# A change to a kernel

A Trainium2 kernel in Tile for eight cores. Each change is traced through the code before it is run; then its result is given, and at the end why.

## The inputs

From the reference program:

~~~python
D_MODEL = 1024
BATCH = 1
SEQ = 1024
DEPTH = 1
ML_H = 4
ML_HD = D_MODEL // 8
ML_W = ML_H * ML_HD
ML_CONV = 4
ML_CHUNK = 64
ATT_H = 8
ATT_KV = 2
ATT_HD = 64
ATT_W = ATT_H * ATT_HD
WINDOW = 128
ATT_BLOCK = WINDOW
ROPE_THETA = 10000.0
MIX_W = ML_W + ATT_W
IN_COLS = 4 * ML_W + 2 * ML_H + ATT_W + 2 * ATT_KV * ATT_HD
D_FF = 2816
FFN_CONV = 3
N_MOD = 6
RMS_EPS = 1e-6
kernel_name = "hybrid_mlstm_swa_convffn_layer"
_drawn_inputs = setup_float32
def setup_float32(seed: int = 0) -> dict:
    key = jax.random.key(0)
    ks = jax.random.split(key, 24)
    f32 = jnp.float32
    nrm = lambda k, shp, s: jax.random.normal(k, shp, f32) * s
    gain = lambda k, shp: 1.0 + 0.05 * jax.random.normal(k, shp, f32)
    L = DEPTH
    f_bias = jnp.linspace(3.0, 6.0, ML_H, dtype=f32)[None, :] + nrm(ks[7], (L, ML_H), 0.1)
    return {
        "x": nrm(ks[0], (BATCH, SEQ, D_MODEL), 1.0),
        "c": nrm(ks[1], (BATCH, D_MODEL), 1.0),
        "w_ada": nrm(ks[2], (L, D_MODEL, N_MOD * D_MODEL), 0.5 * D_MODEL ** -0.5),
        "b_ada": nrm(ks[3], (L, N_MOD * D_MODEL), 0.02),
        "pre_mix_g": gain(ks[4], (L, D_MODEL)),
        "w_in": nrm(ks[5], (L, D_MODEL, IN_COLS), D_MODEL ** -0.5),
        "ml_conv_w": nrm(ks[6], (L, ML_CONV, 2 * ML_W), ML_CONV ** -0.5),
        "ml_conv_b": nrm(ks[8], (L, 2 * ML_W), 0.02),
        "ml_i_b": nrm(ks[9], (L, ML_H), 0.1),
        "ml_f_b": f_bias,
        "ml_norm_g": gain(ks[10], (L, ML_H, ML_HD)),
        "attn_sinks": nrm(ks[11], (L, ATT_H), 1.0),
        "attn_norm_g": gain(ks[12], (L, ATT_W)),
        "w_out": nrm(ks[13], (L, MIX_W, D_MODEL), MIX_W ** -0.5),
        "post_mix_g": gain(ks[14], (L, D_MODEL)),
        "pre_ffn_g": gain(ks[15], (L, D_MODEL)),
        "w_up": nrm(ks[16], (L, D_MODEL, 2 * D_FF), D_MODEL ** -0.5),
        "ffn_conv_w": nrm(ks[17], (L, FFN_CONV, 2 * D_FF), FFN_CONV ** -0.5),
        "ffn_conv_b": nrm(ks[18], (L, 2 * D_FF), 0.02),
        "w_down": nrm(ks[19], (L, D_FF, D_MODEL), D_FF ** -0.5),
        "post_ffn_g": gain(ks[20], (L, D_MODEL)),
    }
def setup_float32(seed=0):
    import zlib
    import numpy as np
    out = dict(_drawn_inputs(seed))
    spreads = {}
    factors = {'pre_mix_g': 3.941,
     'ml_conv_b': 64.0,
     'ml_i_b': 200.0,
     'ml_norm_g': 7.908,
     'attn_sinks': 22.9,
     'attn_norm_g': 4.366,
     'post_mix_g': 4.058,
     'pre_ffn_g': 2.942,
     'ffn_conv_b': 7.449,
     'post_ffn_g': 4.208}
    for name, (base, spread) in spreads.items():
        noise = np.random.default_rng([zlib.crc32(name.encode()), seed]).standard_normal(out[name].shape)
        drawn = base * np.exp(spread * noise) if base else spread * noise
        out[name] = __import__('jax').numpy.asarray(drawn.astype(out[name].dtype))
    for name, factor in factors.items():
        out[name] = (out[name] * factor).astype(out[name].dtype)
    return out
def setup_inputs():
    return {k: jnp.asarray(v).astype(jnp.bfloat16) for k, v in setup_float32(0).items()}
~~~

## The kernel

This version passes the check below. Parts that the changes do not touch are left out, as marked.

~~~python
import math
import numpy as np
import ml_dtypes
import concourse.bass as bass
from concourse import mybir
from concourse.replica_groups import get_dma_mask_from_physical, logical_to_physical_core_id
BF = mybir.dt.bfloat16
F32 = mybir.dt.float32
I32 = mybir.dt.int32
ET = mybir.EngineType
OP = mybir.AluOpType
AF = mybir.ActivationFunctionType
AX = mybir.AxisListType
NEG = -1e30
EPS = 1e-6
LN_S = math.log(0.25 / math.sqrt(128.0))
def input_shard_spec():
    return {
        "w_down": (None, "hbm", None),
        "w_ada": (None, ("core_a", "core_b", "hbm"), None),
        "c": (None, ("core_a", "core_b", "hbm")),
    }
# ... lines 23 to 52 left out
def _peer(arm, r):
    ph = logical_to_physical_core_id(arm.logical - arm.logical % 8 + r, 0)
    me = int(arm) % 128
    return dict(pid=ph % 8, routing_id=arm.pa.rid, dma_engine_mask=get_dma_mask_from_physical(me, ph))
def _from(arm, r):
    ph = logical_to_physical_core_id(arm.logical - arm.logical % 8 + r, 0)
    return bin(get_dma_mask_from_physical(ph, int(arm) % 128)).count("1")
def kernel(tc, ins, outs):
# ... lines 61 to 65 left out
    V, S, G, T = nc.vector, nc.scalar, nc.gpsimd, nc.tensor
    dep = mybir.DependencyInfo(mybir.DependencyClass.Sync, mybir.DependencyReason.DATA)
    def x2d(n):
        a = ins[n]
        return a.rearrange("o a b -> (o a) b")
    with tc.sbuf_pool(name="sb", bufs=1) as sb, tc.psum_pool(name="ps", bufs=1) as ps:
        def st(shape, dt, name, tag=None):
            return sb.tile(shape, dt, name=name, tag=tag or name)
        def pt(shape=(128, 512), dt=F32, tag="b", bufs=4, name="pb"):
            return ps.tile(list(shape), dt, name=name, tag=tag, bufs=bufs)
        def rsqrt(y, x, bias, scale=1.0):
            t = sb.tile([128, 4], F32, name="lt", tag="lt", bufs=2)[:, 0:x.shape[1]]
            S.activation(t, x, AF.Ln, bias=bias, scale=scale)
            S.activation(y, t, AF.Exp, scale=-0.5)
# ... lines 80 to 105 left out
        hxo = st([128, 8, 132], BF, "hxo")
        vaug = st([128, 4, 129], BF, "vaug")
        va = st([128, 2, 2, 65], BF, "va")
        Sx, Sc, Ae, rst = (st([128, 4, 8], F32, n) for n in ("Sx", "Sc", "Ae", "rst"))
# ... lines 110 to 113 left out
        V.memset(hxo[:, :, 130:132], 0.0)
        V.memset(vaug[:, :, 128:129], 1.0)
        V.memset(va[:, :, :, 64:65], 1.0)
        V.memset(Sx[:], 0.0)
# ... lines 118 to 120 left out
        def ld(t, src, eng=None):
            return (eng or nc.sync).dma_start(out=t, in_=src)
        with tc.manual_schedule(engines={ET.PE, ET.Activation, ET.DVE, ET.Pool, ET.SP}), \
# ... lines 124 to 127 left out
            A_ = nc.scalar
# ... lines 129 to 164 left out
            def bulk(t, src):
                d = ld(t, src)
                if len(chain) >= 3:
                    tc.add_manual_dep(d.ins, chain[-3].ins.name, dep, reason="pace")
                chain.append(d)
            wi = {}
            def load_wi(nm, lo, n):
                t = st([128, 8, n], BF, "wi_" + nm)
                wi[nm] = t
                for i in range(n // 256):
                    bulk(t[:, :, i * 256:(i + 1) * 256], win[:, :, lo + i * 256:lo + (i + 1) * 256])
            def load_main():
                load_wi("v", 1024, 512)
                for d in chain:
                    tc.add_manual_dep(d.ins, m1mm.ins.name, dep, reason="pace")
                ld(kt[:, 0:148], d_kt[bass.ds(pid * 128, 128), 0:148])
                load_wi("k", 512, 512)
                ld(kt[:, 148:532], d_kt[bass.ds(pid * 128, 128), 148:532])
                load_wi("kv", 2568, 256)
                load_wi("a", 2056, 512)
                load_wi("q", 0, 512)
            def load_main2():
                load_wi("o", 1536, 512)
                n0 = len(chain)
                for i in range(2):
                    bulk(wa2[:, i * 2048:(i + 1) * 2048], wada[:, 2048 + i * 2048:4096 + i * 2048])
                for m in smc:
                    tc.add_manual_dep(chain[n0 - 1].ins, m.ins.name, dep, reason="pace")
                for i in (2, 3, 0, 1):
                    bulk(wo[:, 2 * i:2 * i + 2, :], wov[:, 2 * i:2 * i + 2, :])
# ... lines 195 to 199 left out
            def load_wu(j, tag):
                n = 256 if j < 5 else 128
                t = st([128, 8, 2, n], BF, f"wu{j}", tag)
                wu[j] = t
                for gv in range(2):
                    bulk(t[:, :, gv, :], wupv[:, :, bass.ds(cc_ * 1408 + gv * 2816 + j * 256, n)])
            wd = {}
            wdv = x2d("w_down").rearrange("(k p) n -> p k n", p=128)
            def load_wd(j, tag):
                n = 4 if j < 2 else 3
                t = st([128, 4, 1024], BF, f"wd{j}", tag)
                wd[j] = t
                for i in range(0, n, 2):
                    m = min(n, i + 2)
                    bulk(t[:, i:m, :], wdv[:, 4 * j + i:4 * j + m, :])
            pw = pt(tag="y")
            def fill(t, n):
                for _ in range(n):
                    T.matmul(t, warm[:, 0:128], warm[:], start=True, stop=True)
            def warmup(n):
                fill(pw[:], n)
# ... lines 221 to 246 left out
            xsh = st([128, 1024], BF, "xsh", "S2d")
            S.activation(junk[:], xo[:], AF.Square, accum_out=ssx[:, 1:2])
            rsqrt(rx[:, 1:2], ssx[:, 1:2], epsc[:], 1.0 / 1024)
            S.activation(junk[:], xh[:], AF.Square, accum_out=ssx[:, 0:1])
            pca = pt(dt=BF, shape=(128, 1024), tag="y")
            T.transpose(pca[:, 0:56], crA[:], ident[0:56, 0:56])
# ... lines 253 to 255 left out
            V.tensor_scalar_mul(xso[:], xo[:], rx[:, 1:2])
            rsqrt(rx[:, 0:1], ssx[:, 0:1], epsc[:], 1.0 / 1024)
            dq = st([128, 32, 128], BF, "dq", "S8")
            def build_dq(tiles, eng):
                for i in tiles:
                    for tap in range(4):
                        c_ = tap * 8 + i
                        if eng is G:
                            G.tensor_tensor(dq[:, c_, :], ident, ccol[:, c_:c_ + 1].to_broadcast([128, 128]), OP.mult)
                        else:
                            V.tensor_scalar_mul(dq[:, c_, :], ident, ccol[:, c_:c_ + 1])
            AB1 = st([128, 16], F32, "AB1")
            V.tensor_reduce(AB1[:], mod1[:].rearrange("p r f -> p f r"), AX.X, OP.add)
            V.tensor_tensor(AB1[:], AB1[:], cA[:, 8:24], OP.add)
            V.scalar_tensor_tensor(AB1[:, 8:16], AB1[:, 8:16], 1.0, cA[:, 0:8], OP.add, OP.mult)
            phs = []
            def x_t(xs_):
                for k4 in range(2):
                    ph = pt(dt=BF, shape=(128, 1024))
                    for kk in range(4):
                        k = 4 * k4 + kk
                        T.transpose(ph[:, kk * 128:(kk + 1) * 128], xs_[:, k * 128:(k + 1) * 128], ident)
                    phs.append(ph)
# ... lines 279 to 285 left out
            def h_evac(own):
                for kk in range(4):
                    for k4 in range(2):
                        k = 4 * k4 + kk
                        dst = hT[:, k, own * 128:own * 128 + 128]
                        src = phs[(0 if own else 2) + k4][:, kk * 128:(kk + 1) * 128]
                        if k4 == 0:
                            V.tensor_scalar(dst, src, AB1[:, 8 + k:9 + k], AB1[:, k:k + 1], OP.mult, OP.add)
                        else:
                            S.activation(dst, src, AF.Identity, bias=AB1[:, k:k + 1], scale=AB1[:, 8 + k:9 + k])
# ... lines 296 to 313 left out
            V.scalar_tensor_tensor(fr[:], fr[:], 0.0, ge[:], OP.min, OP.subtract)
            V.tensor_tensor_scan(Fr[:], fr[:], zr[:], 0.0, OP.add, OP.add)
            V.tensor_scalar_add(ir[:], pgs[0][0:4, 0:128], bfc_[:, 0:1])
            V.tensor_tensor(ar[:], ir[:], Fr[:], OP.subtract)
# ... lines 318 to 321 left out
            def qk_proj(base, jps=(0, 1)):
                for jp in jps:
                    pu = pt(shape=(128, 2, 256))
                    for jj in range(2):
                        qk_mm(base, jp, jj, pu)
                    qk_cp(base, jp, pu)
            def qk_mm(base, jp, jj, pu):
                j = 2 * jp + jj
                for k in range(8):
                    T.matmul(pu[:, jj, 0:131], wi["q" if base == 0 else "k"][:, k, j * 128:(j + 1) * 128], hT[:, k, 125:256], start=k == 0, stop=k == 7)
            def qk_cp(base, jp, pu):
                i = base + 2 * jp
                (S.copy if jp == (base == 0) else V.tensor_copy)(wie[:, i:i + 2, 0:131], pu[:, :, 0:131])
            def qk_conv(base, mm_only=False):
                pq_ = pt(shape=(128, 4, 128))
                for j in range(4):
                    i = base + j
                    T.matmul(pq_[:, j, :], crow[:], ident[:, 32 + i:33 + i].to_broadcast([128, 128]), start=True, stop=False)
                    for tap in range(4):
                        T.matmul(pq_[:, j, :], dq[:, tap * 8 + i, :], wie[:, i, tap:tap + 128], start=False, stop=tap == 3)
                if mm_only:
                    return pq_
                qk_silu(base, pq_)
            thq = []
            def qk_silu(base, pq_, both=True):
                th = sb.tile([128, 4, 128], F32, name="th", tag="rp1", bufs=1)
                S.activation(th[:], pq_[:], AF.Tanh, scale=0.5)
                if both:
                    V.scalar_tensor_tensor(qkT[:, base:base + 4, :], th[:], 1.0, pq_[:], OP.add, OP.mult)
                else:
                    thq.append(th)
            def gate_cols():
                pT_ = pt(tag="y")
                id4 = identf[0:4, 0:4]
                T.matmul(pT_[:, 12:16], Mr[:, 127:128].to_broadcast([4, 128]), id4, start=True, stop=True)
                T.matmul(pT_[:, 16:20], Fr[:, 127:128].to_broadcast([4, 128]), id4, start=True, stop=True)
                T.transpose(pT_[:, 0:4], ar[:], id4)
                T.transpose(pT_[:, 4:8], Mr[:], id4)
                T.transpose(pT_[:, 8:12], Fr[:], id4)
                return pT_
# ... lines 362 to 365 left out
            qk_proj(4)
            S.copy(vaug[:, :, 0:128], pv[:].rearrange("p (h d) -> p h d", h=4))
            pq4 = qk_conv(4, True)
            pT_ = gate_cols()
            T.transpose(pT_[:, 256:512].bitcast(BF)[:, 0:24], crC[:], ident[0:24, 0:24])
            GC = st([128, 20], F32, "GC")
# ... lines 372 to 381 left out
            V.tensor_tensor(al, ar[:], ah, OP.subtract)
            V.tensor_tensor(wv[:], vaug[:], wsb[:].unsqueeze(2).to_broadcast([128, 4, 129]), OP.mult)
            qk_silu(4, pq4)
            V.tensor_copy(cC[:], pT_[:, 256:512].bitcast(BF)[:, 0:24])
            pkv = pt(shape=(128, 2, 256))
            def kv_proj(i):
                for k in range(8):
                    T.matmul(pkv[:, i, :], hT[:, k, i * 128:(i + 1) * 128], wi["kv"][:, k, :], start=k == 0, stop=k == 7)
            kv_proj(0)
            kv_proj(1)
            S.copy(va[:, :, :, 0:64], pkv[:, :, 128:256].rearrange("p t (h d) -> p t h d", h=2))
            ktok = st([128, 512], BF, "ktok")
            pk = pt(dt=BF, shape=(128, 1024), tag="y")
            for h in range(4):
                T.transpose(pk[:, h * 128:(h + 1) * 128], qkT[:, 4 + h, :], ident)
            S.copy(ktok[:], pk[:, 0:512])
            def q_proj():
                pq = pt()
                for k in range(8):
                    T.matmul(pq[:, 0:256], hT[:, k, 128:256], wi["a"][:, k, len(pqs) * 256:(len(pqs) + 1) * 256], start=k == 0, stop=k == 7)
                pqs.append(pq)
# ... lines 403 to 405 left out
            for i in range(2):
                pC = pt(shape=(128, 2, 256), tag="y")
                for hh in range(2):
                    h = 2 * i + hh
                    T.matmul(pC[:, hh, 0:129], ktok[:, h * 128:(h + 1) * 128], wv[:, h, :], start=True, stop=True)
                smc.append(S.copy(stm[:, i * 258:(i + 1) * 258].rearrange("p (h d) -> p h d", h=2), pC[:, :, 0:129]))
            load_main2()
            frow = st([88, 128], BF, "frow")
            fcw = x2d("ffn_conv_w")
            def load_frow():
                for tap in range(3):
                    for gv in range(2):
                        i = (tap * 2 + gv) * 11
                        ld(frow[i:i + 11, :], fcw[tap:tap + 1, bass.ds(ccg * 1408 + gv * 2816, 1408)].rearrange("o (k p) -> (o k) p", p=128), G)
                for gv in range(2):
                    i = 66 + gv * 11
                    ld(frow[i:i + 11, :], ins["ffn_conv_b"][:, bass.ds(ccg * 1408 + gv * 2816, 1408)].rearrange("o (k p) -> (o k) p", p=128), G)
# ... lines 423 to 436 left out
            t1 = sb.tile([128, 2, 2, 64], F32, name="rp1", tag="rp1", bufs=1)
            t2 = sb.tile([128, 2, 2, 64], F32, name="rp2", tag="rp2", bufs=1)
# ... lines 439 to 442 left out
            V.tensor_tensor(t2[:, :, :, 32:64], ksrc[:, :, :, 0:32], rb(96, 32), OP.mult)
            V.tensor_tensor(kr[:], t1[:], t2[:], OP.add)
            for g in range(2):
                if g:
                    q_proj()
                pq = pqs[g]
                t1 = sb.tile([128, 4, 64], F32, name="rq1", tag=f"rq1{g}", bufs=1)
                t2 = sb.tile([128, 4, 64], F32, name="rq2", tag=f"rq2{g}", bufs=1)
# ... lines 451 to 454 left out
                V.tensor_tensor(t2[:, :, 32:64], qsrc[:, :, 0:32], rq(96, 32), OP.mult)
                V.tensor_tensor(qr[:, :, g, :], t1[:], t2[:], OP.add)
            kaT = st([128, 256], BF, "kaT")
            qaT = st([128, 4, 128], BF, "qaT")
            ptk = pt(dt=BF, shape=(128, 1024), tag="y")
            for i in range(2):
                T.transpose(ptk[:, i * 128:(i + 1) * 128], kr[:, i, :, :].rearrange("p g d -> p (g d)"), ident)
            S.copy(kaT[:], ptk[:, 0:256])
            psc = {}
            def masks():
                for p in range(2):
                    for g in range(2):
                        pb = pt(shape=(128, 2, 256), tag="y")
                        psc[p, g] = pb
                        T.matmul(pb[:], ident, am[:].unsqueeze(1).to_broadcast([128, 2, 256]), start=True, stop=False)
            masks()
            pu0 = pt(shape=(128, 2, 256))
            qk_mm(0, 0, 0, pu0)
            ptq = pt(dt=BF, shape=(128, 1024), tag="b")
            for i in range(4):
                T.transpose(ptq[:, i * 128:(i + 1) * 128], qr[:, i, :, :].rearrange("p g d -> p (g d)"), ident)
            qk_mm(0, 0, 1, pu0)
            S.copy(qaT[:], ptq[:, 0:512].rearrange("p (i t) -> p i t", i=4))
            nsk = st([128, 2, 4], F32, "nsk")
            V.tensor_scalar_mul(nsk[:], sink[:].rearrange("p (g i) -> p g i", g=2), -1.0)
            mx, nm, esk = (st([128, 2, 4], F32, n) for n in ("mx", "nm", "esk"))
            pr = st([128, 2, 4, 256], BF, "pr", "S4b")
            for (p, g), pb in psc.items():
                for ii in range(2):
                    T.matmul(pb[:, ii, :], qaT[64 * g:64 * g + 64, 2 * p + ii, :], kaT[64 * g:64 * g + 64, :], start=False, stop=ii == 1)
            qk_cp(0, 0, pu0)
            pu1 = pt(shape=(128, 2, 256))
            for jj in range(2):
                qk_mm(0, 1, jj, pu1)
            sAF = stall[:, :, 516:532].bitcast(F32).rearrange("p j f -> p f j")
            Ax = st([128, 4, 8], F32, "Ax")
            Mp = st([128, 4], F32, "Mp")
            flat = lambda t: t[:].rearrange("p h j -> p (h j)")
            for p in range(2):
                c2 = slice(2 * p, 2 * p + 2)
                for g in range(2):
                    V.reduce_max(mx[:, g, c2], psc[p, g][:], AX.X)
                    if (p, g) == (1, 1):
                        V.tensor_tensor(Sx[:, :, 0:7], sAF[:, 4:8, :], pc[:, 2:9].unsqueeze(1).to_broadcast([128, 4, 7]), OP.mult)
                    V.scalar_tensor_tensor(nm[:, g, c2], mx[:, g, c2], -0.125, nsk[:, g, c2], OP.mult, OP.min)
            V.tensor_tensor_scan(flat(Sc), flat(rst), flat(Sx), 0.0, OP.mult, OP.add)
            V.tensor_tensor(Ae[:, :, 0:7], sAF[:, 0:4, :], pc[:, 10:17].unsqueeze(1).to_broadcast([128, 4, 7]), OP.add)
            V.tensor_tensor(Ax[:], Ae[:], Sc[:], OP.add)
            V.reduce_max(Mp[:], Ax[:], AX.X)
            for p in range(2):
                for g in range(2):
                    for ii in range(2):
                        i = 2 * p + ii
                        S.activation(pr[:, g, i, :], psc[p, g][:, ii, :], AF.Exp, bias=nm[:, g, i:i + 1], scale=0.125)
                    if (p, g) == (0, 0):
                        S.copy(wie[:, 2:4, 0:131], pu1[:, :, 0:131])
            pm2 = pt()
            pq_ = qk_conv(0, True)
            pTs = st([128, 4, 2, 2, 128], BF, "pTs", "wi_kv")
            load_wu(0, None)
            load_wd(0, "wi_k")
            load_wu(1, None)
            load_wu(2, None)
            V.tensor_tensor(Ax[:], Ax[:], Mp[:].unsqueeze(2).to_broadcast([128, 4, 8]), OP.subtract)
            Axb = st([128, 4, 8], BF, "Axb")
            S.activation(Axb[:], Ax[:], AF.Exp)
            qs = {}
            def carry_i(j, eng):
                q_ = sb.tile([128, 4, 128], BF, name="qs", tag="qs", bufs=7)
                eng.tensor_tensor(q_[:], ident.unsqueeze(1).to_broadcast([128, 4, 128]), Axb[:, :, j:j + 1].to_broadcast([128, 4, 128]), OP.mult)
                qs[j] = q_
            def p_t(i, en):
                pp = pt(dt=BF, shape=(128, 1024), tag="y")
                for g in range(2):
                    for kb in range(2):
                        T.transpose(pp[:, (g * 2 + kb) * 128:(g * 2 + kb + 1) * 128], pr[:, g, i, kb * 128:(kb + 1) * 128], ident)
                if i == 1:
                    T.transpose(pp[:, 512:600], frow[:], ident[0:88, 0:88])
                (S.copy if en is S else V.tensor_copy)(pTs[:, i, :, :, :].rearrange("p g k t -> p (g k t)"), pp[:, 0:512])
                return pp
            for j in (0, 1):
                carry_i(j, G)
            p_t(0, V)
            pfr = p_t(1, V)
            fcol = st([128, 88], F32, "fcol")
            em2 = st([128, 4], F32, "em2")
            Mt = st([128, 4], F32, "Mt")
            V.tensor_tensor(Mt[:], MF[:, 0:4], Mp[:], OP.max)
            V.tensor_copy(fcol[:], pfr[:, 512:600])
            V.scalar_tensor_tensor(em2[:], MF[:, 4:8], -1.0, Mt[:], OP.mult, OP.subtract)
            V.tensor_scalar_min(em2[:], em2[:], 40.0)
            V.tensor_tensor(esk[:], nm[:], nsk[:], OP.subtract)
            qk_silu(0, pq_, False)
            po = pt()
            def o_mm(ks):
                for k in ks:
                    T.matmul(po[:], hT[:, k, 128:256], wi["o"][:, k, :], start=k == 0, stop=k == 7)
            o_mm(range(2))
            pE = pt(shape=(128, 4, 128))
            T.matmul(pE[0:4, 0, 0:1], Mp[:], identf[:, 0:1], start=True, stop=True)
            o_mm(range(2, 4))
            p_t(2, S)
            p_t(3, S)
            Mpr = st([4, 1], F32, "Mpr")
            V.tensor_copy(Mpr[:], pE[0:4, 0, 0:1])
            Mtr = st([4, 128], F32, "Mtr")
            V.tensor_scalar_max(Mtr[:], Mr[:], Mpr[:, 0:1])
            V.tensor_scalar_mul(nMh, Mtr[:], -1.0)
            V.scalar_tensor_tensor(nMl, Mtr[:], -1.0, nMh, OP.mult, OP.subtract)
            S.activation(E2r, Mtr[:], AF.Exp, bias=Mpr[:, 0:1], scale=-1.0)
            V.scalar_tensor_tensor(qkT[:, 0:4, :], thq[0][:], 1.0, pq_[:], OP.add, OP.mult)
            S.activation(esk[:], esk[:], AF.Exp)
            S.activation(em2[:], em2[:], AF.Exp, scale=2.0)
            o_mm(range(4, 8))
            for j in range(32):
                T.matmul(pm2[:, j:j + 1], wa2[:, j * 128:(j + 1) * 128], cact[:], start=True, stop=True)
            m2p = st([128, 32], F32, "m2p")
            V.tensor_copy(m2p[:], pm2[:, 0:32])
            carry_i(2, G)
            minc = cx.remote_dma_broadcast_einops(mod2[:], m2p[:], remote_sem=s_m2, repeat="R p f -> S p R f")
            carry_i(3, G)
            cx.wait_inc(s_m2, minc, acquire=[mod2[:]])
            carry_i(4, G)
            carry_i(5, V)
            poa = [pt(shape=(128, 4, 128), tag="y") for _ in range(2)]
            for g in range(2):
                for i in range(4):
                    for kb in range(2):
                        T.matmul(poa[g][:, i, 0:65], pTs[:, i, g, kb, :], va[:, kb, g, :], start=kb == 0, stop=kb == 1)
            DT = st([128, 4, 128], BF, "DT")
            pD = pt(shape=(128, 4, 128))
            sel = [ident[:, h:h + 1].to_broadcast([128, 128]) for h in range(4)]
            T.matmul(pD[:], ident, cmask.unsqueeze(1).to_broadcast([128, 4, 128]), start=True, stop=False)
            for h in range(4):
                for t_ in rows5[0:2]:
                    T.matmul(pD[:, h, :], t_[:], sel[h], start=False, stop=False)
            for h in range(4):
                T.matmul(pD[:, h, :], sel[h], rows5[2][:], start=False, stop=False)
                T.matmul(pD[:, h, :], sel[h], rows5[3][:], start=False, stop=h == 3)
            for h in range(4):
                T.matmul(pE[:, h, :], sel[h], rows5[4][:], start=True, stop=True)
            oat = st([128, 2, 4, 64], F32, "oat")
            rd = st([128, 2, 4], F32, "rd")
            for g in range(2):
                V.tensor_tensor(rd[:, g, :], poa[g][:, :, 64], esk[:, g, :], OP.add)
            V.reciprocal(rd[:], rd[:])
            for g in range(2):
                V.tensor_tensor(oat[:, g, :, :], poa[g][:, :, 0:64], rd[:, g, :].unsqueeze(2).to_broadcast([128, 4, 64]), OP.mult)
            carry_i(6, V)
            qE = st([128, 4, 128], BF, "qE", "wv")
            V.tensor_tensor(qE[:], qkT[:, 0:4, :], pE[:], OP.mult)
            G.tensor_scalar(em2[:], em2[:], EPS, 1e-36, OP.mult, OP.max)
            sg = st([128, 4, 128], BF, "sg")
            S.activation(sg[:], po[:].rearrange("p (h d) -> p h d", h=4), AF.Tanh, scale=0.5)
            S.preload_act_table_set("natural_log_exp_and_others")
            S.activation(DT[:], pD[:], AF.Exp, bias=lnS[:])
            ssa = st([128, 1], F32, "ssa")
            S.activation(junk[:, 0:512], oat[:].rearrange("p g i d -> p (g i d)"), AF.Square, accum_out=ssa[:])
            ra = st([128, 1], F32, "ra")
            rsqrt(ra[:], ssa[:], epsc[:], 1.0 / 512)
            hcat = st([128, 8, 128], BF, "hcat", "S2a")
            S.mul(hcat[:, 4:8, :].rearrange("p a b -> p (a b)"), oat[:].rearrange("p g i d -> p (g i d)"), ra[:])
            G.tensor_scalar(sg[:], sg[:], 1.0, 0.5, OP.add, OP.mult)
            pS = pt()
            for h in range(4):
                T.matmul(pS[:, h * 128:(h + 1) * 128], qkT[:, 4 + h, :], qkT[:, h, :], start=True, stop=True)
            sD = st([128, 4, 128], BF, "sD")
            cst = st([128, 4, 129], BF, "cst")
            pCs = [pt(shape=(128, 2, 256)) for _ in range(2)]
            pths = []
            for h in range(4):
                for j in range(7):
                    T.matmul(pCs[h // 2][:, h % 2, 0:129], qs[j][:, h, :], stall[:, j, h * 129:(h + 1) * 129], start=j == 0, stop=j == 6)
            pth = pt(dt=BF, shape=(128, 1024))
            for k in range(4):
                T.transpose(pth[:, k * 128:(k + 1) * 128], hcat[:, 4 + k, :], ident)
                pths.append(pth[:, k * 128:(k + 1) * 128])
            V.tensor_tensor(sD[:], pS[:].rearrange("p (h t) -> p h t", h=4), DT[:], OP.mult)
            pN = [pt(shape=(128, 2, 256)) for _ in range(2)]
            for h in range(4):
                T.matmul(pN[h // 2][:, h % 2, 0:128], sD[:, h, :], vaug[:, h, 0:128], start=h % 2 == 0, stop=False)
            hcT = st([128, 8, 128], BF, "hcT", "S2c")
            V.tensor_copy(cst[:, 0:2, :], pCs[0][:, :, 0:129])
            S.copy(cst[:, 2:4, :], pCs[1][:, :, 0:129])
            yb = [slice(0, 512), slice(512, 768), slice(768, 1024)]
            qs_ = [slice(256 * q, 256 * q + 256) for q in range(4)]
            py = [pt(tag="y", shape=(128, 256)) for _ in qs_]
            for h in range(4):
                T.matmul(pN[h // 2][:, h % 2, 0:128], qE[:, h, :], cst[:, h, 0:128], start=False, stop=h % 2 == 1)
            pden = pCs[0][:, 0, 140:144]
            for h in range(4):
                T.matmul(pden[:, h:h + 1], sD[:, h, :], vaug[:, h, 128:129], start=True, stop=False)
                T.matmul(pden[:, h:h + 1], qE[:, h, :], cst[:, h, 128:129], start=False, stop=True)
            AB2 = st([128, 32], F32, "AB2")
            V.tensor_reduce(AB2[:], mod2[:].rearrange("p r f -> p f r"), AX.X, OP.add)
            G.tensor_tensor(AB2[:], AB2[:], cA[:, 24:56], OP.add)
            G.tensor_tensor(AB2[:, 0:8], AB2[:, 0:8], cC[:, 0:8], OP.mult)
            G.tensor_tensor(AB2[:, 24:32], AB2[:, 24:32], cC[:, 16:24], OP.mult)
            G.tensor_scalar_add(AB2[:, 16:24], AB2[:, 16:24], 1.0)
            G.tensor_tensor(AB2[:, 16:24], AB2[:, 16:24], cC[:, 8:16], OP.mult)
            def out_mm(hf, js=range(4)):
                kq = [(hf * 4 + j, q) for j in js for q in range(4)]
                for k, q in kq if hf else sorted(kq, key=lambda t: t[1]):
                    T.matmul(py[q][:], hcT[:, k, :], wo[:, k, qs_[q]], start=k == 4, stop=k == 3)
            for h in range(4):
                V.tensor_scalar_mul(hcT[:, 4 + h, :], pths[h], ccol[:, 44 + h:45 + h])
            out_mm(1, (0, 1))
            pc2 = pt()
            T.transpose(pc2[0:32, 0:128], AB2[:], identf)
            out_mm(1, (2, 3))
            dn, d2, ssm, rm = (st([128, 4], F32, n) for n in ("dn", "d2", "ssm", "rm"))
            V.tensor_copy(dn[:], pden)
            V.scalar_tensor_tensor(d2[:], dn[:], EPS, dn[:], OP.mult, OP.mult)
            V.tensor_tensor(d2[:], d2[:], em2[:], OP.max)
            numS = st([128, 4, 128], BF, "numS")
            for h in range(4):
                S.activation(junk[:, 0:128], pN[h // 2][:, h % 2, 0:128], AF.Square, accum_out=ssm[:, h:h + 1])
            V.tensor_tensor(numS[:, 0:2, :], pN[0][:, :, 0:128], sg[:, 0:2, :], OP.mult)
            V.scalar_tensor_tensor(d2[:], ssm[:], 1.0 / 128, d2[:], OP.mult, OP.add)
            m2b = st([32, 128], BF, "m2b")
            S.copy(m2b[:], pc2[0:32, 0:128])
            rsqrt(rm[:], d2[:], 0.0)
            V.tensor_tensor(numS[:, 2:4, :], pN[1][:, :, 0:128], sg[:, 2:4, :], OP.mult)
            for h in (0, 1, 2):
                V.tensor_scalar_mul(hcat[:, h, :], numS[:, h, :], rm[:, h:h + 1])
            for h in (3,):
                S.mul(hcat[:, h, :], numS[:, h, :], rm[:, h:h + 1])
            def gain_rows(gi, base, nb, cp):
                p_ = pt()
                for j in range(4):
                    r = base + nb * 4 + j
                    T.matmul(p_[:, j * 128:(j + 1) * 128], ident[0:32, r:r + 1].to_broadcast([32, 128]), m2b[:], start=True, stop=True)
                cp(G12[gi][:, nb * 512:(nb + 1) * 512], p_[:])
            G12 = [st([128, 1024], BF, f"G{i}") for i in range(2)]
            for jp, en in ((0, V), (1, S)):
                pth = pt(dt=BF, shape=(128, 1024))
                for j in range(2):
                    T.transpose(pth[:, j * 128:(j + 1) * 128], hcat[:, jp * 2 + j, :], ident)
                for j in range(2):
                    k = jp * 2 + j
                    (V.tensor_scalar_mul if en is V else S.mul)(hcT[:, k, :], pth[:, j * 128:(j + 1) * 128], ccol[:, 40 + k:41 + k])
            gain_rows(0, 0, 0, S.copy)
            gain_rows(0, 0, 1, S.copy)
            out_mm(0)
            ssy = st([128, 5], F32, "ssy")
            tx = st([128, 2, 4], F32, "tx")
            tx2 = st([128, 2], F32, "tx2")
            tt = st([128, 1024], BF, "tt", "S4b")
            junk2 = st([128, 256], BF, "junk2")
            ry, r1, ss1 = (st([128, 1], F32, n) for n in ("ry", "r1", "ss1"))
            x1 = st([128, 1024], BF, "x1", "S2d")
            def sums(q, a, src, n):
                S.activation(junk[:, 0:src.shape[1]], src, AF.Square, accum_out=a[:, q:q + 1])
                if q == 0:
                    V.tensor_scalar(a[:, n:n + 1], a[:, 0:1], 1.0 / 1024, EPS, OP.mult, OP.add)
                elif q < n - 1:
                    V.scalar_tensor_tensor(a[:, n:n + 1], a[:, q:q + 1], 1.0 / 1024, a[:, n:n + 1], OP.mult, OP.add)
            def t_y(q):
                V.tensor_tensor(tt[:, qs_[q]], py[q][:], G12[0][:, qs_[q]], OP.mult)
            def t_dot(q, b):
                V.scalar_tensor_tensor(junk2[:], tt[:, qs_[q]], b, (xo if b == 2.0 else tt)[:, qs_[q]], OP.mult, OP.mult,
                                       accum_out=tx[:, int(b) - 1, q:q + 1])
            t_y(0)
            for q in range(4):
                if q < 3:
                    t_y(q + 1)
                sums(q, ssy, py[q][:], 4)
                if q < 3:
                    S.activation(junk[:, 256:512], tt[:, qs_[q]], AF.Square, accum_out=tx[:, 0, q:q + 1])
                else:
                    t_dot(q, 1.0)
                t_dot(q, 2.0)
            rsqrt(ry[:], ssy[:, 3:4], ssy[:, 4:5], 1.0 / 1024)
            for nb in range(2):
                gain_rows(1, 24, nb, S.copy)
            V.tensor_reduce(tx2[:], tx[:], AX.X, OP.add)
            V.scalar_tensor_tensor(ss1[:], tx2[:, 0:1], ry[:], tx2[:, 1:2], OP.mult, OP.add)
            V.scalar_tensor_tensor(ss1[:], ss1[:], ry[:], ssx[:, 1:2], OP.mult, OP.add)
            rsqrt(r1[:], ss1[:], epsc[:], 1.0 / 1024)
            dgx, dgt = (st([128, 128], BF, n) for n in ("dgx", "dgt"))
            S.preload_act_table_set("gelu_apprx_tanh_and_others")
            V.tensor_scalar_mul(dgx[:], ident, r1[:])
            V.tensor_scalar(dgt[:], ident, r1[:], ry[:], OP.mult, OP.mult)
            hlast = st([128, 8, 2], BF, "hlast")
            pf = pt()
            fill(pf[:], 14)
            def h2_evac(k, src, en):
                if en is S:
                    S.activation(hxo[:, k, 2:130], src, AF.Identity, bias=AB2[:, 8 + k:9 + k], scale=AB2[:, 16 + k:17 + k])
                else:
                    V.tensor_scalar(hxo[:, k, 2:130], src, AB2[:, 16 + k:17 + k], AB2[:, 8 + k:9 + k], OP.mult, OP.add)
            for k4 in range(4):
                ph = pt()
                for kk in range(2):
                    k = k4 * 2 + kk
                    ks = slice(k * 128, (k + 1) * 128)
                    T.matmul(ph[:, kk * 128:(kk + 1) * 128], xo[:, ks], dgx[:], start=True, stop=False)
                    T.matmul(ph[:, kk * 128:(kk + 1) * 128], tt[:, ks], dgt[:], start=False, stop=True)
                for kk in range(2):
                    h2_evac(k4 * 2 + kk, ph[:, kk * 128:(kk + 1) * 128], S if k4 % 2 else V)
            hl = V.tensor_copy(hlast[:], hxo[:, :, 128:130])
            def load_late():
                n0 = len(chain)
                load_wu(3, "wa2")
                load_wd(1, "wi_v")
                load_wu(4, "wi_a")
                load_wd(2, "wi_q")
                load_wu(5, "wi_kv")
                for d in chain[n0:n0 + 3]:
                    tc.add_manual_dep(d.ins, hl.ins.name, dep, reason="pace")
            load_late()
            for arm in tc.SwitchCoreId([ET.Pool], n=128):
                me = arm.logical % 8
                cx.remote_dma(hxp[:], hxo[:], remote_sem=s_h, **_peer(arm, me ^ 1))
                if me < 7:
                    cx.remote_dma(halo1[:], hlast[:], remote_sem=s_halo, **_peer(arm, me + 1))
                if me % 2 == 1 and me < 7:
                    cx.remote_dma(halo2[:], hlast[:], remote_sem=s_halo, **_peer(arm, me + 2))
                n = 0
                if me > 0:
                    n += _from(arm, me - 1)
                if me % 2 == 1 and me > 1:
                    n += _from(arm, me - 2)
                cx.wait_inc(s_h, _from(arm, me ^ 1), acquire=[hxp[:]])
                if n:
                    cx.wait_inc(s_halo, n, acquire=[halo1[:], halo2[:]])
            for arm in tc.SwitchCoreId([ET.Pool], n=128):
                me = arm.logical % 8
                nl = sum(_from(arm, r) for r in range(me + 1, 8))
                if nl:
                    cx.wait_inc(s_loc, nl, acquire_for_writing=[stm[:]], block_collective=True)
            aT = st([128, 2, 11, 128], BF, "aT", "wi_o")
            aTo, aTp = aT[:, 0], aT[:, 1]
            yq = [pt(tag="y") for _ in range(4)]
            def up_mm(ct, hx, pu, lo, hi):
                for gv in range(2):
                    for k in range(8):
                        T.matmul(pu[gv][:, gv, lo:hi], wu[ct // 2][:, k, gv, (ct % 2) * 128:(ct % 2) * 128 + 128], hx[:, k, lo:hi], start=k == 0, stop=k == 7)
            def act0(ct, pu):
                res = []
                for gv in range(2):
                    t0 = sb.tile([128, 128], F32, name="f0", tag="f0", bufs=6)
                    i = (4 + gv) * 11 + ct
                    S.activation(t0[:], pu[gv][:, gv, 2:130], AF.Identity, bias=fcol[:, 66 + gv * 11 + ct:67 + gv * 11 + ct], scale=fcol[:, i:i + 1])
                    res.append(t0)
                return res
            def conv(ct, pu, t0s):
                f = lambda tap, gv: fcol[:, (tap * 2 + gv) * 11 + ct:(tap * 2 + gv) * 11 + ct + 1]
                t1s, res = [], []
                def tap1(gv):
                    t1 = sb.tile([128, 128], F32, name="f1", tag="f1", bufs=4)
                    V.scalar_tensor_tensor(t1[:], pu[gv][:, gv, 1:129], f(1, gv), t0s[gv][:], OP.mult, OP.add)
                    t1s.append(t1)
                def tap0(gv):
                    t2 = sb.tile([128, 128], BF, name="f2", tag="f2", bufs=6)
                    V.scalar_tensor_tensor(t2[:], pu[gv][:, gv, 0:128], f(0, gv), t1s[gv][:], OP.mult, OP.add)
                    res.append(t2)
                for op, gv in ((tap1, 0), (tap0, 0), (tap1, 1), (tap0, 1)) if pu[0] is not pu[1] else ((tap1, 0), (tap1, 1), (tap0, 0), (tap0, 1)):
                    op(gv)
                return res
            def gate(ct, own, res, en=G):
                gg = sb.tile([128, 128], BF, name="gg", tag="gg", bufs=3)
                S.activation(gg[:], res[0][:], AF.Gelu_apprx_tanh)
                en.tensor_tensor((aTo if own else aTp)[:, ct, :], gg[:], res[1][:], OP.mult)
            def down(ct, own):
                a = aTo if own else aTp
                for nb in range(2):
                    n = 256 if own and nb else 512
                    T.matmul(yq[(0 if own else 2) + nb][:, 0:n], a[:, ct, :], wd[ct // 4][:, ct % 4, nb * 512:nb * 512 + n],
                             start=ct == 0, stop=ct == 10)
            V.scalar_tensor_tensor(hxp[:, :, 0:2], hlast[:], pc[:, 1:2], halo2[:], OP.mult, OP.add)
            V.tensor_copy(hxp[:, :, 130:132], halo1[:])
            NE = 2
            early = []
            for ct in range(NE):
                pu = pt(shape=(128, 2, 256))
                pu = [pu, pu]
                up_mm(ct, hxo, pu, 0, 130)
                early.append((ct, conv(ct, pu, act0(ct, pu))))
            V.tensor_copy(hxo[:, :, 0:2], halo1[:])
            waits = []
            pend, pendp = [], []
            for ct, r_ in early:
                pp = pt(shape=(128, 2, 256))
                up_mm(ct, hxp, [pp, pp], 0, 132)
                t0p = act0(ct, [pp, pp])
                for tap, n in ((0, 2), (1, 1)):
                    for gv in range(2):
                        i = (tap * 2 + gv) * 11 + ct
                        V.scalar_tensor_tensor(r_[gv][:, 0:n], pp[:, gv, 132 - n:132], fcol[:, i:i + 1], r_[gv][:, 0:n], OP.mult, OP.add)
                for w in waits:
                    gate(*w)
                waits = [(ct, True, r_), (ct, False, conv(ct, [pp, pp], t0p))]
                pend.append((ct, True))
                pendp.append((ct, False))
            KEEP, sent = 5, False
            order = []
            for ct in range(NE, 6):
                order += [(ct, False), (ct, True)]
            order += [(ct, False) for ct in range(6, 11)] + [(ct, True) for ct in range(6, 11)]
            for ct, own in order:
                last = (ct, own) == order[-1]
                pu = pt(shape=(128, 2, 256))
                pus = [pu, pt(shape=(128, 2, 256)) if last else pu]
                up_mm(ct, hxo if own else hxp, pus, 0, 130)
                t0s = act0(ct, pus)
                r_ = conv(ct, pus, t0s)
                for w in waits:
                    gate(*w)
                waits = [(ct, own, r_)]
                if len(pendp) > (0 if own and ct > 5 else 2):
                    down(*pendp.pop(0))
                elif len(pend) > (2 if ct < NE + 1 else KEEP):
                    down(*pend.pop(0))
                (pend if own else pendp).append((ct, own))
                if (ct, own) == (3, True):
                    for q in range(3):
                        V.scalar_tensor_tensor(x1[:, yb[q]], tt[:, yb[q]], ry[:], xo[:, yb[q]], OP.mult, OP.add)
                if own and ct > 5 and not pendp and not sent:
                    sent = True
                    yp = st([128, 1024], BF, "yp", "S2c")
                    V.tensor_copy(yp[:, 0:512], yq[2][:])
                    S.copy(yp[:, 512:1024], yq[3][:])
                    for arm in tc.SwitchCoreId([ET.Pool], n=128):
                        me = arm.logical % 8
                        cx.remote_dma(yr[:], yp[:], remote_sem=s_y, **_peer(arm, me ^ 1))
                        cx.wait_inc(s_y, _from(arm, me ^ 1), acquire=[yr[:]])
            gate(*waits[0], en=V)
            S.preload_act_table_set("natural_log_exp_and_others")
            yo = [yq[0], yq[1][:, 0:256], pt(tag="y", shape=(128, 256))]
            def down_q(ct, q):
                T.matmul(yo[q][:], aTo[:, ct, :], wd[ct // 4][:, ct % 4, yb[q]], start=ct == 0, stop=ct == 10)
            for ct, own in pend[:-1]:
                down_q(ct, 0)
            for q in range(2):
                T.matmul(yo[q][:], ident, yr[:, yb[q]], start=False, stop=False)
            down_q(10, 0)
            for ct, own in pend:
                down_q(ct, 1)
            for ct in range(10):
                down_q(ct, 2)
            T.matmul(yo[2][:], ident, yr[:, yb[2]], start=False, stop=False)
            down_q(10, 2)
            ssf = st([128, 4], F32, "ssf")
            tf = st([128, 1024], F32, "tf", "S4b")
            rf = st([128, 1], F32, "rf")
            for q in range(3):
                sums(q, ssf, yo[q][:], 3)
                V.tensor_tensor(tf[:, yb[q]], yo[q][:], G12[1][:, yb[q]], OP.mult)
            rsqrt(rf[:], ssf[:, 2:3], ssf[:, 3:4], 1.0 / 1024)
            ob = st([128, 1024], BF, "ob", "S2a")
            of = out.rearrange("o a b -> (o a) b")
            for q in range(4):
                V.scalar_tensor_tensor(ob[:, qs_[q]], tf[:, qs_[q]], rf[:], x1[:, qs_[q]], OP.mult, OP.add)
            for arm in tc.SwitchCoreId([ET.Pool], n=128):
                me = arm.logical % 8
                for q, s_ in enumerate(s_o):
                    if me:
                        cx.remote_dma(gath[:, q, me - 1, :], ob[:, qs_[q]], remote_sem=s_, **_peer(arm, 0))
                    else:
                        cx.wait_inc(s_, sum(_from(arm, r) for r in range(1, 8)), acquire=[gath[:, q, :, :]])
            with tc.If(pid == 0):
                nc.sync.dma_start(out=of[0:128, :], in_=ob[:])
                for q in range(4):
                    nc.sync.dma_start(out=of[128:1024, qs_[q]].rearrange("(r p) n -> p r n", p=128), in_=gath[:, q, :, :])
~~~

## The check

Each version is built for the chip and then run in the instruction-level simulator with its race detector on. The run must end, and the outputs must be finite and agree with the reference within bounds. A version can fail by a data race, a semaphore race, a deadlock, NaN or inf, wrong values, a read of memory that it has not written, or a refusal by the build. The simulator fills memory that was never written with NaN and refuses most reads of bytes that still belong to an earlier tile. Tile gives a tile its slot at its first write; tiles of one tag take their slots in the order in which the code first writes them, while other ready work may be reordered; a deadlock over slots is found when the kernel is built.

## Change 1, to the kernel above

~~~diff
--- before.py
+++ after.py
@@ -625,14 +625,14 @@
             for h in range(4):
                 for j in range(7):
                     T.matmul(pCs[h // 2][:, h % 2, 0:129], qs[j][:, h, :], stall[:, j, h * 129:(h + 1) * 129], start=j == 0, stop=j == 6)
+            V.tensor_tensor(sD[:], pS[:].rearrange("p (h t) -> p h t", h=4), DT[:], OP.mult)
+            pN = [pt(shape=(128, 2, 256)) for _ in range(2)]
+            for h in range(4):
+                T.matmul(pN[h // 2][:, h % 2, 0:128], sD[:, h, :], vaug[:, h, 0:128], start=h % 2 == 0, stop=False)
             pth = pt(dt=BF, shape=(128, 1024))
             for k in range(4):
                 T.transpose(pth[:, k * 128:(k + 1) * 128], hcat[:, 4 + k, :], ident)
                 pths.append(pth[:, k * 128:(k + 1) * 128])
-            V.tensor_tensor(sD[:], pS[:].rearrange("p (h t) -> p h t", h=4), DT[:], OP.mult)
-            pN = [pt(shape=(128, 2, 256)) for _ in range(2)]
-            for h in range(4):
-                T.matmul(pN[h // 2][:, h % 2, 0:128], sD[:, h, :], vaug[:, h, 0:128], start=h % 2 == 0, stop=False)
             hcT = st([128, 8, 128], BF, "hcT", "S2c")
             V.tensor_copy(cst[:, 0:2, :], pCs[0][:, :, 0:129])
             S.copy(cst[:, 2:4, :], pCs[1][:, :, 0:129])
@@ -652,8 +652,8 @@
             G.tensor_tensor(AB2[:, 24:32], AB2[:, 24:32], cC[:, 16:24], OP.mult)
             G.tensor_scalar_add(AB2[:, 16:24], AB2[:, 16:24], 1.0)
             G.tensor_tensor(AB2[:, 16:24], AB2[:, 16:24], cC[:, 8:16], OP.mult)
-            def out_mm(hf, js=range(4)):
-                kq = [(hf * 4 + j, q) for j in js for q in range(4)]
+            def out_mm(hf, js=range(4), qr_=range(4)):
+                kq = [(hf * 4 + j, q) for j in js for q in qr_]
                 for k, q in kq if hf else sorted(kq, key=lambda t: t[1]):
                     T.matmul(py[q][:], hcT[:, k, :], wo[:, k, qs_[q]], start=k == 4, stop=k == 3)
             for h in range(4):
@@ -672,8 +672,8 @@
             V.tensor_tensor(numS[:, 0:2, :], pN[0][:, :, 0:128], sg[:, 0:2, :], OP.mult)
             V.scalar_tensor_tensor(d2[:], ssm[:], 1.0 / 128, d2[:], OP.mult, OP.add)
             m2b = st([32, 128], BF, "m2b")
+            rsqrt(rm[:], d2[:], 0.0)
             S.copy(m2b[:], pc2[0:32, 0:128])
-            rsqrt(rm[:], d2[:], 0.0)
             V.tensor_tensor(numS[:, 2:4, :], pN[1][:, :, 0:128], sg[:, 2:4, :], OP.mult)
             for h in (0, 1, 2):
                 V.tensor_scalar_mul(hcat[:, h, :], numS[:, h, :], rm[:, h:h + 1])
@@ -694,13 +694,15 @@
                     k = jp * 2 + j
                     (V.tensor_scalar_mul if en is V else S.mul)(hcT[:, k, :], pth[:, j * 128:(j + 1) * 128], ccol[:, 40 + k:41 + k])
             gain_rows(0, 0, 0, S.copy)
-            gain_rows(0, 0, 1, S.copy)
-            out_mm(0)
+            out_mm(0, qr_=(0,))
+            gain_rows(0, 0, 1, V.tensor_copy)
+            out_mm(0, qr_=(1, 2, 3))
             ssy = st([128, 5], F32, "ssy")
             tx = st([128, 2, 4], F32, "tx")
             tx2 = st([128, 2], F32, "tx2")
             tt = st([128, 1024], BF, "tt", "S4b")
             junk2 = st([128, 256], BF, "junk2")
+            sqp = st([128, 256], F32, "sqp")
             ry, r1, ss1 = (st([128, 1], F32, n) for n in ("ry", "r1", "ss1"))
             x1 = st([128, 1024], BF, "x1", "S2d")
             def sums(q, a, src, n):
@@ -719,7 +721,10 @@
                 if q < 3:
                     t_y(q + 1)
                 sums(q, ssy, py[q][:], 4)
-                if q < 3:
+                if q < 2:
+                    G.tensor_tensor(sqp[:], tt[:, qs_[q]], tt[:, qs_[q]], OP.mult)
+                    G.tensor_scalar(sqp[:], sqp[:], 1.0, 0.0, OP.mult, OP.add, accum_out=tx[:, 0, q:q + 1])
+                elif q < 3:
                     S.activation(junk[:, 256:512], tt[:, qs_[q]], AF.Square, accum_out=tx[:, 0, q:q + 1])
                 else:
                     t_dot(q, 1.0)
~~~

### Trace

1. The hunks, in order.
- Hunk 1 moves `sD`, the two `pN` tiles and their first four matmuls ahead of `pth` and its four transposes. It touches tag "b" (4 PSUM banks).
- Hunk 2 gives `out_mm` a parameter `qr_`, a subset of the four `py` tiles.
- Hunk 3 swaps `rsqrt(rm...)` and the `m2b` copy on ScalarE.
- Hunk 4 splits `out_mm(0)` into q=0 and q=1..3 around the second `gain_rows`, whose evacuation goes to VectorE. It also adds `sqp`, [128, 256] F32, 1 KiB per partition.
- Hunk 5 replaces the ScalarE square of `tt` for q=0 and 1 by two GpSimd instructions that write `sqp` and `tx[:, 0, q]`.

2. Slots of tag "b" up to hunk 1. First writes run `pq_`, `po`, `pE`, `pm2`, `pD`, `pS`, `pCs[0]`, `pCs[1]`. `pD` takes a fifth place, so it waits for `pq_`, whose last reader is the `qkT[:, 0:4, :]` instruction, above it in the code. `pS` and the two `pCs` take the banks of `pm2`, `po` and `pE` as `m2p`, the `sg` Tanh and `qE` release them. The four banks then hold `pD`, `pS`, `pCs[0]`, `pCs[1]`.

3. Does the new first-write order `pN[0]`, `pN[1]`, `pth` close a cycle? `pN[0]` needs `pD`'s bank, free after `S.activation(DT[:], pD[:], AF.Exp, ...)`. `pN[1]` needs `pS`'s bank, free after the `sD` multiply. Both readers precede the matmuls through data in any case, because the matmuls read `sD`.
`pth` is then the third, with `pCs[0]`, `pCs[1]`, `pN[0]`, `pN[1]` held. `pCs[0]` lives until `V.tensor_copy(dn[:], pden)`, which lies behind `pth` in PE order. `pCs[1]` is freed by `S.copy(cst[:, 2:4, :], pCs[1][:, :, 0:129])`.

4. That copy stands after the transposes in the code, but on ScalarE. It needs only the `pCs[1]` matmuls, which PE issued earlier. ScalarE's preceding work, `S.mul(hcat[:, 4:8, :]...)`, reads `oat` and `ra`, not `pth`. So PE may stall at `pth` while ScalarE runs on, and no cycle forms.
Looking ahead to a release written later in the code was already required: in the old order `pth` took `pD`'s bank, `pN[0]` took `pS`'s, and `pN[1]` waited for this same copy. The count of banks agrees with bufs=4.

5. `pc2` comes next on tag "b". Live then are `pCs[0]`, `pN[0]`, `pN[1]`, `pth`. `pth` is freed by the four `V.tensor_scalar_mul(hcT[:, 4 + h, :], pths[h], ...)`, issued before `pc2`. VectorE's order (`sD`, `cst`, `AB2` reduction, `hcT`) waits on nothing behind `pc2`: `sD` needs `pS` and `DT`; `cst` needs `pCs[0]`.

6. Accumulation bits of the moved matmuls. For `pN[0]`, h=0 has start=True over columns 0:128 and clears its bank; h=1 has start=False over 256:384 and overwrites cleared bits. `pN[1]` does the same with h=2 and 3. The `qE` matmuls add later, with start=False throughout. The transposes of `pth` between them land in another bank, so they cannot clear `pN`'s bits. `pden` uses columns 140:144 of `pCs[0]`; its start=True clears bits but, as the Trainium skill's PSUM page states, not data, and the `cst` copy of that bank is a tracked prior reader.

7. `out_mm` splitting. `out_mm(1, (0, 1))` keeps the default `range(4)`: k=4 starts q=0..3, k=5 adds; then k=6, 7. `out_mm(0, qr_=(0,))` gives k=0,1,2,3 on `py[0]`, stop at 3. The second call gives q=1, 2, 3, each with k=0..3. All sixteen products occur once. `gain_rows(0, 0, 1, ...)` writes its own tag "b" bank; `py` is on tag "y", so the open `py[1..3]` groups keep their bits. The name `qr_` is distinct from the tile `qr`.

8. ScalarE swap. `rm` needs `d2`, which needs `ssm` from ScalarE squares issued earlier and `dn` from `pden`; nothing there needs `m2b`. `m2b` is read first in `gain_rows`, after both. `pc2` holds its bank slightly longer. The next tag "b" tile, `pth` for jp=0, can use the bank of `pCs[0]`, freed by `dn`. The jp=1 tile can use `pc2`'s bank or `pN[0]`'s; their readers do not depend on that `pth`. `hcat[:, 3, :]` on ScalarE follows `rm` in the code, and Tile tracks its data.

9. `gain_rows(0, 0, 1, V.tensor_copy)`: VectorE reads PSUM fp32 and writes bf16 SBUF, legal. It writes `G12[0][:, 512:1024]`, first read by `t_y(2)`, on VectorE behind it; Tile tracks that dependency. Before it VectorE runs the jp=0 `hcT` scaling, so PE's q=0 matmuls are not held by the new copy. They also need `hcT` 2 and 3 from ScalarE, which wait on `pth` jp=1 only.

10. GpSimd squares. Operands `tt`, `sqp`, `tx` are all SBUF, so the rule against PSUM on GpSimd holds. `t_y(q)` writes `tt[:, qs_[q]]` before the read: `t_y(0)` before the loop, `t_y(1)` at trip 0. Trips 0 and 1 use GpSimd; trip 2 uses ScalarE; trip 3 uses `t_dot(3, 1.0)`. So all of `tx[:, 0, 0:4]` is written, and `tx[:, 1, 0:4]` by `t_dot(q, 2.0)`, before `V.tensor_reduce(tx2[:], tx[:], ...)`.

11. Is `sqp` raced? Trip 0 writes it, the scalar instruction rewrites it in place, and trip 1 reuses it. Each Q7 core keeps its 16 partitions, and Tile adds whatever waits the pair needs. `tt` shares "S4b" with `tf`; the GpSimd readers of `tt` become part of its release, and `x1` reads `tt` later still. GpSimd's next items, the core switch and its sends, wait on `hxo`, which itself waits on `tx`; program order agrees.

12. Is the accumulator form legal and right on GpSimd? `G.tensor_scalar(sqp[:], sqp[:], 1.0, 0.0, OP.mult, OP.add, accum_out=...)` takes x·1; an accumulator that sums with add gives Σ tt², the value the ScalarE square gave. All of it is fp32, so no low-precision accumulation arises. The Trainium skill describes accumulator outputs for VectorE and ScalarE and does not say whether GpSimd has one. No printed line settles it; this stays open as a build risk.

13. `sqp` adds 1 KiB per partition; the total cannot be formed because allocations are left out.

14. Weighing. The bank order, bits, `out_mm` cover and `tx` coverage all close. The riskiest new access is `pth`'s bank, closed by `S.copy(cst[:, 2:4, :], pCs[1][:, :, 0:129])`. The residual is the GpSimd `accum_out`, which a builder could refuse, with wrong sums a smaller second. The forecast is that the version passes, with a refusal by the build as the next likeliest result.

Verdict before the run: it passes the check (chance of passing: 68 in 100).

### Result

The version was refused by the build.

~~~text
AssertionError: tensor_scalar on nc.gpsimd: accum_out (TensorScalarCacheReduce) is a Vector-engine-only form (neuron-cc: NCC_IBIR766); use nc.vector.tensor_scalar
~~~

## Trying a fix

Step 12 left this open. The message answers it: `accum_out` of `tensor_scalar` (TensorScalarCacheReduce, NCC_IBIR766) is Vector-only, and `G.tensor_scalar(sqp[:], ...)` asks for it on GpSimd. The repair can sum `sqp` elsewhere, while GpSimd keeps the square, which takes no accumulator.

~~~diff
--- before.py
+++ after.py
@@ -724,5 +724,5 @@
                 if q < 2:
                     G.tensor_tensor(sqp[:], tt[:, qs_[q]], tt[:, qs_[q]], OP.mult)
-                    G.tensor_scalar(sqp[:], sqp[:], 1.0, 0.0, OP.mult, OP.add, accum_out=tx[:, 0, q:q + 1])
+                    V.tensor_reduce(tx[:, 0, q:q + 1], sqp[:].unsqueeze(1), AX.X, OP.add)
                 elif q < 3:
                     S.activation(junk[:, 256:512], tt[:, qs_[q]], AF.Square, accum_out=tx[:, 0, q:q + 1])
~~~

VectorE now sums `sqp` in fp32 with the form of the printed `tx2` reduction: [128, 1, 256] in, [128, 1] out. GpSimd's second square waits for the first sum, which waits only for the first square, so no cycle arises. PSUM use and tile sizes are unchanged. What remains is a refusal of the size-1 dimension, or a lack of SBUF for the 1 KiB of `sqp`, which the first message may have hidden; both look small. Chance of passing: 87 in 100.

The patched version passed the check.

The run confirms that the build accepts the size-1 dimension and that the outputs, which depend on both slices' sums, agree within bounds; the patched version was not run on a chip. The patch cures the fault for the check. It gives up the sums on GpSimd, which keeps both squares. The forecast's "waits only for the first square" is false: on VectorE that sum also stands behind `t_y(1)` and the `V.tensor_scalar` in `sums`, which reads a ScalarE square.

## Why change 1 failed

The rule comes from the builder's assertion: the accumulator form of `tensor_scalar` belongs to the Vector engine alone. `G.tensor_scalar` without that operand is accepted: the passing kernel has it on `em2` and `sg`. Before the change the squares of `tt` for q=0, 1 and 2 came from `S.activation(..., AF.Square, accum_out=...)` on ScalarE, whose accumulator output the build accepts.

On a chip. The build refuses this version, so no program exists and nothing reaches a chip.

The trace in hindsight. Step 12 met the deciding operand, said that "No printed line settles it", and left it "open as a build risk". Step 14 then ranked it a residual below a pass. Step 10 had tested the engine legality of the same two instructions only by the memory of their operands; the instruction form came up only in step 12, where it was left unsettled.

The evidence leaned further than step 12 allowed. Every `accum_out` in the printed passing kernel is on `S` or `V`, and none is on `G`. The Trainium skill's page "VectorE: DVE Perf Modes" calls an op that writes out its accumulator two instructions, a main one and an accumulator read. Its page "Advanced Engine Details and Errata" lists the per-partition accumulator, "for fused tensor-scalar + reduce", under DVE. Together these make this line the likeliest first failure, as the build comes before any run.

The bank order in step 3, the sixteen `out_mm` products in step 7 and the coverage of `tx` in step 10 hold on a recount. The patched version keeps all three and passes.

To carry over. When a change moves a reduction to GpSimd, check the exact form there, `accum_out` included, and not only the op's name and the memory of its operands: `tensor_scalar` with `accum_out` is refused on `nc.gpsimd`.
